# A change to a kernel

A Trainium2 kernel in raw Bass. Each change is traced through the code before it is run; then its result is given, and at the end why.

## The inputs

From the reference program:

~~~python
D_MODEL = 1024
BATCH = 1
SEQ = 256
DEPTH = 2
N_META = 16
GRID_W = 64
GLA_HEADS = 4
GLA_DK = 64
GLA_DV = 128
GLA_KEY = GLA_HEADS * GLA_DK
GLA_VAL = GLA_HEADS * GLA_DV
GLA_RANK = 16
GLA_TAU = 16.0
CHUNK = 64
ATT_HEADS = 8
ATT_KV_HEADS = 2
HEAD_DIM = 64
ATT_Q = ATT_HEADS * HEAD_DIM
ATT_KV = ATT_KV_HEADS * HEAD_DIM
Q_BLOCK = 128
ROPE_THETA = 10000.0
D_FF = 2816
EPS = 1e-6
IN_SIZES = (GLA_KEY, GLA_KEY, GLA_VAL, GLA_VAL, GLA_RANK, GLA_RANK,
            ATT_Q, ATT_KV, ATT_KV, D_MODEL, D_MODEL)
D_IN = sum(IN_SIZES)
SPLIT_POINTS = tuple(int(s) for s in np.cumsum(IN_SIZES)[:-1])
POOL_WINDOWS = (2, 4, 8, 16)
N_POOL_GROUPS = len(POOL_WINDOWS)
POOL_GROUP_DIM = D_MODEL // 8
POOL_DIM = N_POOL_GROUPS * POOL_GROUP_DIM
N_HEADS = D_MODEL // 128
QK_NOPE = 64
QK_ROPE = 32
V_DIM = 64
Q_LORA = 384
KV_LORA = 256
ATTN_DIM = N_HEADS * V_DIM
D_FF_2 = 4 * D_MODEL
N_MOD = 6
IN_SPLITS = (POOL_DIM, Q_LORA, KV_LORA, QK_ROPE, D_MODEL, D_MODEL)
def setup_inputs(seed=0):
    out = dict(first_inputs(seed))
    for name, value in second_inputs(seed + 1).items():
        if name != "x":
            out[name + "_2"] = value
    return out
def setup_inputs(seed=0):
    import zlib
    import numpy as np
    out = dict(_drawn_inputs(seed))
    spreads = {}
    factors = {'gla_b2': 3.128,
     'gla_gn': 6.023,
     'q_norm': 8.0,
     'k_norm': 8.0,
     'b_merge': 8.0,
     'final_norm': 2.754,
     'ln1_g_2': 8.0,
     'ln2_g_2': 4.576,
     'b_ada_2': 2.669,
     'q_norm_g_2': 8.0,
     'kv_norm_g_2': 8.0,
     'pool_scale_2': 8.0,
     'final_g_2': 2.82}
    for name, (base, spread) in spreads.items():
        noise = np.random.default_rng([zlib.crc32(name.encode()), seed]).standard_normal(out[name].shape)
        drawn = base * np.exp(spread * noise) if base else spread * noise
        out[name] = __import__('jax').numpy.asarray(drawn.astype(out[name].dtype))
    for name, factor in factors.items():
        out[name] = (out[name] * factor).astype(out[name].dtype)
    return out
~~~

## The kernel

This version passes the check below. Parts that the changes do not touch are left out, as marked.

~~~python
from collections import namedtuple
from contextlib import ExitStack
import numpy as np
import concourse.bass as bass
from concourse import mybir
F32 = mybir.dt.float32
F32R = mybir.dt.float32r
I32 = mybir.dt.int32
ACT = mybir.ActivationFunctionType
ALU = mybir.AluOpType
AX = mybir.AxisListType.X
P = 128
L = 2
D = 1024
KD = D // P
META = 16
SEQ = 256
T = META + SEQ
N = SEQ
# ... lines 20 to 27 left out
TILES = [(0, META), (META, P), (META + P, P)]
# ... lines 29 to 37 left out
QK = NOPE + ROPE
# ... lines 39 to 42 left out
RAW_W, UNIT_W = 2816, 1408
# ... lines 44 to 46 left out
PAIRS = [q ^ 16 for q in range(32)]
# ... lines 48 to 57 left out
G_FN, G_FG, G_ALL = 0, 8, 16
TA, TB, TN = slice(0, T), slice(META, T), slice(0, N)
# ... lines 60 to 64 left out
def packed(cols):
    return TN if cols == TB else cols
def stream(x, kk, cols):
    if isinstance(x, Lying):
        past = x.at + x.turn * (kk % 2)
        return x.tile[:, kk, cols.start + past:cols.stop + past]
    return x[:, kk, cols]
Lying = namedtuple("Lying", "tile at turn")
FLAT, TURNED, SHIFTED = (32, 0, 0), (0, 0, 32), (24, 56, 0)
PLACE = {("ffn", 0, 0): FLAT, ("mix", 0): FLAT, ("ffn", 0, 1): FLAT, ("ffn", 1, 0): FLAT, ("mix", 1): (40, 8, 0), ("ffn", 1, 1): TURNED,
# ... lines 75 to 77 left out
def streams(c, stage):
    hi, lo = {"h": (c.h_hi, c.h_lo), "a": (c.a_hi, c.a_lo), "b": (c.b_hi, c.b_lo), "y": (c.y_hi, c.y_lo)}.get(stage[0], (c.xn_hi, c.xn_lo))
    at_hi, at_lo, turn = PLACE[stage]
    return Lying(hi, at_hi, turn), Lying(lo, at_lo, turn)
MIX1 = 25
M2_UNITS = ([[1024, 1024]] * 2 + [[1024, 256]] + [[1024, 1024]] * 3 + [[768, 768], [768, 1024]] + [[1024, 1024]] * 3 + [[1024, 512]] + [[1024, 1024]] * 12)
def weight_stream():
    blocks, units, first, at = [], [], {}, 0
# ... lines 86 to 117 left out
BLOCKS, UNITS, FIRST = weight_stream()
# ... lines 119 to 130 left out
    def up(self, name, key=None, by=1):
        self.count[name] += by
        if key is not None:
            assert (name, key) not in self.value, (name, key)
            self.value[name, key] = self.count[name]
        return self.sem[name], by
    def at(self, name, key):
        return self.sem[name], self.known[name, key] if self.known else 1
# ... lines 139 to 141 left out
class Chip:
    def __init__(self, nc, ctx, args):
        self.nc, self.arg = nc, args
        self.bank = [ctx.enter_context(nc.psum_tensor(f"bank{i}", [P, 512], F32)) for i in range(8)]
        place, end = nc.sbuf_base, nc.sbuf_top
        def sb(name, shape, dt=F32, line=64, past=0):
            nonlocal place
            at = (place - past + line - 1) // line * line + past
            place = at + 4 * int(np.prod(shape[1:]))
            assert place <= end, (name, place, end)
            return nc.alloc_sbuf_tensor_at(name, shape, dt, offset=at)
# ... lines 153 to 155 left out
        self.xn_hi, self.xn_lo = streamed("xn", KD)
        self.sumsq, self.sq, self.sq2 = (sb(n, [P, T]) for n in ("sumsq", "sq", "sq2"))
        self.sq_pair = nc.alloc_sbuf_tensor_at("sq_pair", [P, 2, T], F32, offset=place - 4 * 2 * T)
        self.rstd = sb("rstd", [P, T + 2])
        self.full, self.gate = sb("full", [P, 2, T]), sb("gate", [P, 2, T])
        self.raw = [sb("raw_a", [P, RAW_W]), sb("raw_b", [P, RAW_W])]
# ... lines 162 to 167 stand in the diff
        self.vg = sb("vg", [P, G_ALL])
        self.mod_all = sb("mod_all", [P, L, 48])
        self.v2, self.gain = sb("v2", [P, L, V2_ALL]), sb("gain", [P, L, 2, KD])
        self.cos2, self.sin2 = sb("cos2", [P, N]), sb("sin2", [P, N])
        block_start = place
        self.v1, self.bada, self.half = sb("v1", [P, V1_ALL]), sb("bada", [P, L, 48]), sb("half", [P, 20])
        self.att = [sb(f"att{i}", [P, T]) for i in range(4)]
        self.msk = sb("msk", [P, 2, T], I32)
        shared = place
        self.h_hi, self.h_lo = streamed("h", KF)
        self.early = [tuple(h[:, :, :].rearrange("p k t -> p (k t)")[:, at + D * i:at + D * i + D] for h, at in ((self.h_hi, 4976), (self.h_lo, 4944))) for i in range(2)]
        self.c_rows, self.ada_raw = sb("c_rows", [P, D]), sb("ada_raw", [P, 2 * D])
        self.angle, self.turns, self.rest = (sb(n, [96, N]) for n in ("angle", "turns", "rest"))
        self.posi = sb("posi", [96, N], I32)
        ffn_end = place
        place = shared
        self.qa, self.ka = sb("qa", [P, 2, T]), sb("ka", [P, 2, T])
        self.vtok, self.r_act = sb("vtok", [P, 3, 512]), sb("r_act", [P, 4, T])
        self.qb, self.kb, self.kdup = sb("qb", [P, 4, T]), sb("kb", [P, T]), sb("kdup", [P, 2, T])
# ... lines 187 to 190 left out
        self.stat, self.qb_meta = sb("stat", [P, 16]), sb("qb_meta", [P, 4, META])
        reused = place
        self.la = sb("la", [P, 4, T])
        self.e_cum, self.kend_t = sb("e_cum", [P, 2, T]), sb("kend_t", [P, 2, 3, P])
        end_la, place = place, reused
        self.a_hi, self.a_lo = streamed("a", 4)
        place = reused = max(place, end_la, ffn_end)
        self.lr_raw = sb("lr_raw", [P, 256])
        self.lr_both = sb("lr_both", [P, KD, 2 * LR], F32R)
        self.lr_hi, self.lr_lo = self.lr_both[:, :, 0:LR], self.lr_both[:, :, LR:2 * LR]
# ... lines 201 to 207 stand in the diff
        self.y_hi, self.y_lo = streamed("y", KD)
        place = block_start
        shared = place
        self.f_hi, self.f_lo = streamed("f", KF2, N)
        self.xg = sb("xg", [P, KD, N])
        assert place <= end - 8 * N - 64
        place = shared
# ... lines 215 to 220 left out
        latent = place
# ... lines 222 to 231 left out
        place = latent
        self.y2_hi, self.y2_lo = streamed("y2", KD, N)
        cst = self.cst
        self.ident, self.ones, self.eps = cst[:, C_ID:C_ID + P], cst[:, C_ONE:C_ONE + P], cst[:, C_EPS:C_EPS + 1]
        self.is_meta = cst[:, C_META:C_META + 1]
VALUE_TILE_BANKS = [0, 5, 0, 1]
QUERY_BANKS, KEY_BANKS, VALUE_BANKS = [5, 0, 4], [1, 7], [2, 3]
def whole_tile(t):
    return slice(TILES[t][0], TILES[t][0] + P)
# ... lines 241 to 247 left out
    return at if at in (4, 5) else (2, 3, 0, 1)[at - 6] if 5 < at < 10 else at % 4 if at < 22 else (at + 1) % 4
def gate_of(at):
    return at - 10 if at < 12 else at - 14 if at < 22 else at - 15
def f_of(c, n, cols=TN):
    return (c.full, c.gate)[n // 2 % 2][:, n % 2, cols]
ROPE_UNITS = [FIRST["mix2", l] + 5 for l in range(L)]
def weights_of(c, u):
    w = UNITS[u][2]
    if u in ROPE_UNITS:
        both = rope_weights(c, u)
# ... lines 258 to 264 left out
    block, at, w = UNITS[u]
# ... lines 266 to 291 left out
def sync_program(c, k):
# ... lines 293 to 303 left out
    def load(n):
        col, first, count = BLOCKS[n]
# ... lines 306 to 309 left out
        if n == 2:
            for i in range(2):
                half = slice(col + i * D, col + i * D + D)
# ... lines 313 to 324 left out
        at = (f * 12 + j) * 2 * D
# ... lines 326 to 379 left out
def tensor_program(c, k):
    pe, bank, cst = c.nc.tensor, c.bank, c.cst
    free = [[] for _ in range(8)]
    def take(b):
        for name, key in free[b]:
            pe.wait_ge(*k.at(name, key))
        free[b] = []
# ... lines 387 to 399 left out
    def tile(u, b, cols, xh, xl, k_tiles=KD, rows=P):
# ... lines 401 to 423 left out
    def tiles_as_ready(u, b0, cols, xh, xl, stage, lead=None):
# ... lines 425 to 459 left out
    def half_tiles(u, bs, cols, xh, xl, ready=()):
# ... lines 461 to 489 left out
        free[b] = [("rstd", key)]
    def ffn(l, f):
        u, stage, cols = FIRST["gu", l, f], ("ffn", l, f), LIVE[l] if f else TA
        to, (hh, hl) = packed(cols), streams(c, ("h", l, f))
# ... lines 494 to 528 left out
        free[4] = []
# ... lines 530 to 534 left out
    def gla(l):
# ... lines 536 to 549 left out
                    pe.wait_ge(*k.at("tile_a", ("v", l, i)))
# ... lines 551 to 560 left out
        live = LIVE[l]
        for p in range(2):
# ... lines 563 to 565 left out
            def meta(j):
# ... lines 567 to 570 left out
            if live == TA:
                meta(0).then_inc(*k.up("gla_mm", ("meta", l, p)))
# ... lines 573 to 577 left out
            if live == TA:
                pe.wait_ge(*k.at("gla_mm", ("meta", l, p)))
# ... lines 580 to 607 left out
            for b, h, _ in heads:
# ... lines 609 to 611 left out
                free[4] = [("gla_a", ("root", l, h))]
                free[b] = [("gla_v", ("normed", l, h))]
                yield
    def attention(l):
        b_s, b_t, b_o = 5, 6, 7
        live = LIVE[l]
        for j in range(6):
            if j:
                pe.wait_ge(*k.at("att_a", ("square", l, j - 1)))
                take(b_s)
                cols = live if j < 5 else TA
                pe.matmul(bank[b_s][:, cols], cst[:, C_BLK:C_BLK + P], c.sq2[:, cols], start=True, stop=True).then_inc(
                    *k.up("att_mm", ("sum", l, j - 1)))
                free[b_s] = [("att_a", ("root", l, j - 1))]
# ... lines 626 to 651 stand in the diff
                        m = pe.matmul(o[:, 0:META], c.vb[:, t, g * 64:g * 64 + 64], c.lt[:, t, lc:lc + META], start=t == 0, stop=t == 2,
                                      skip_group_check=True)
            m.then_inc(*k.up("att_mm", ("o", l, p)))
            free[b_o] = [("x_lo", ("b", l, p))]
        pe.wait_ge(*k.at("att_v", ("rope", l)))
        if live == TA:
            take(b_s)
# ... lines 659 to 687 stand in the diff
            if j == 0:
                take(5 + t)
            m = pe.transpose(bank[5 + t][:, j * P:(j + 1) * P], c.gates[:, j, whole_tile(t)], c.ident)
        m.then_inc(*k.up("att_mm", ("values", l, j)))
    def values_b_turned(l):
        pe.wait_ge(*k.at("tile_a", ("vbT", l)))
        take(4)
        for t in range(3):
            m = pe.transpose(bank[4][:, t * P:(t + 1) * P], c.gates[:, 15, whole_tile(t)], c.ident)
        m.then_inc(*k.up("att_mm", ("values_b", l)))
        free[4] = [("tile_a", ("vb", l))]
    def mixer(l):
        u0, stage, live = FIRST["mix", l], ("mix", l), LIVE[l]
        leading_units(u0, TA, TA, stage)
        chains = [(3, 6, log_gates(l)), (7, 34, gla(l)), (8, 38, attention(l))]
        for u in range(50):
# ... lines 704 to 709 left out
                free[b] = [("tile_a", ("vT", l, u - 4))]
# ... lines 711 to 714 left out
                free[1] = [("tile_a", ("vbT", l))]
# ... lines 716 to 721 left out
                    free[5] = free[6] = free[7] = [("tile_a", ("v", l, 1))]
            elif u < 42:
                branch_b = u in (38, 39, 40, 41)
                bs = (0, 1) if u % 2 == 0 else (2, 3)
                first = {34: "a", 38: "b"}.get(u)
# ... lines 727 to 773 left out
        free[7] = [("rstd", (name, l))]
    def attention2(l):
        b_t, b_o = 6, 7
        for h in range(MH + 1):
# ... lines 778 to 785 left out
            if h < MH:
                b_s = 4 + h % 2
                if h == 0:
                    pe.wait_ge(*k.at("att_a", ("kr", l)))
                    pe.wait_ge(*k.at("tile_a", ("k", l, 3)))
# ... lines 791 to 793 left out
                    pe.wait_ge(*k.at("tile_a", ("q", l, h // 4)))
# ... lines 795 to 800 left out
            if h > 0 and h % 4 == 0:
# ... lines 802 to 804 left out
                    pe.wait_ge(*k.at("tile_a", ("v2", l, 1)))
                take(b_o)
                for p in range(2):
                    for t in range(2):
                        cs = slice(0, 2 * P) if t == 0 else slice(2 * P, 3 * P)
# ... lines 810 to 833 left out
        free[b] = [("tile_a", ("q", l, part - 1))] if part else [("att_a", ("q", l))]
# ... lines 835 to 847 left out
    def values(u):
        wh, wl = weights(u)
        for t, b in enumerate(VALUE_BANKS):
            take(b)
            cs = slice(t * P, (t + 1) * P)
# ... lines 853 to 867 left out
    def mixer2(l):
# ... lines 869 to 875 left out
        for at in range(47):
# ... lines 877 to 892 left out
                    free[b] = [("tile_a", ("k", l, 2 * i + 1))]
# ... lines 894 to 896 left out
                    free[b] = [("tile_a", ("v2", l, t))]
            elif at == 22:
                pool_project(u, l)
                free[2] = free[3] = [("tile_a", ("pw", l, 3))]
            elif at < 39:
                bs = (0, 1) if at % 2 else (2, 3)
# ... lines 903 to 936 left out
def scalar_program(c, k):
    nc, bank, cst = c.nc, c.bank, c.cst
# ... lines 939 to 954 left out
        act.activation(dst, src, ACT.Ln, bias=c.eps, scale=scale).then_inc(*k.up(line))
        act.wait_ge(*k.newest(line))
        act.activation(dst, dst, ACT.Exp, scale=-0.5).then_inc(*k.up(line, key))
# ... lines 958 to 960 left out
    def square(m, cols, key):
        if m > 2:
            act.wait_ge(*k.at("sums", (key, m - 2)))
        dst = (c.sq, c.sq2)[m % 2][:, 0:cols.stop - cols.start] if m else c.sumsq[:, cols]
        act.activation(dst, c.x[:, m, cols], ACT.Square).then_inc(*k.up("square_a", (key, m)))
    def before_norm(stage, kk, gain, cols, to):
        hi = stream(streams(c, stage)[0], kk, to)
        act.activation(hi, c.x[:, kk, cols], ACT.Copy, scale=gain[:, kk:kk + 1]).then_inc(*k.up("x_hi", ("g", *stage, kk)))
    def normalised(stage, cols, to, held):
# ... lines 970 to 972 left out
        for kk in range(KD):
            f, hi = c.full[:, kk % 2, 0:to.stop - to.start], stream(streams(c, stage)[0], kk, to)
# ... lines 975 to 994 left out
    def shift_column(l, first):
        act.wait_ge(*k.at("mod_v", ("gain", l)))
        hi = streams(c, ("ff" if first else "ln1", l))[0]
# ... lines 998 to 1023 left out
    def ffn(l, f, after):
        u, stage, cols = FIRST["gu", l, f], ("ffn", l, f), LIVE[l] if f else TA
        to = packed(cols)
# ... lines 1027 to 1043 left out
        for g in range(4):
# ... lines 1045 to 1056 left out
            for s in range(4):
                if not (g == 3 and s == 3):
                    split_hi(u + 4)
                if s >= 2:
# ... lines 1061 to 1069 left out
                    else:
# ... lines 1071 to 1075 left out
                        act.activation(c.gate[:, m % 2, 0:N] if m else c.sumsq2[:, :], c.x[:, m, TB], ACT.Square,
                                       scale=c.vg[:, G_FN + m:G_FN + m + 1]).then_inc(*k.up("square_a", ("fn", m)))
# ... lines 1078 to 1094 left out
    def gla(l):
        for i in range(4):
# ... lines 1097 to 1115 left out
            for s, ch in enumerate(order[:n_sums]):
                act.activation(c.states[:, i, s, :], bank[3 if CHUNKS[ch][1] else 2][:, s * P:(s + 1) * P], ACT.Copy, scale=c.decay[:, i, ch:ch + 1]).then_inc(
                    *k.up("gla_a", ("kv", l, i) if s == n_sums - 1 else None))
            yield
        live = LIVE[l]
        def square(h, to=c.sq):
            act.activation(to[:, live], bank[2 + h % 2][:, live], ACT.Square).then_inc(*k.up("gla_a", ("square", l, h)))
        for p in range(2):
# ... lines 1124 to 1137 left out
            for h in (2 * p, 2 * p + 1):
# ... lines 1139 to 1145 left out
                act.activation(stream(streams(c, ("a", l))[0], h, packed(live)), c.full[:, 0, live], ACT.Copy).then_inc(*k.up("x_hi", ("a", l, h)))
                yield
    def attention(l):
        b_s, b_t, b_o = 5, 6, 7
        live = LIVE[l]
        for j in range(6):
            if j:
                act.wait_ge(*k.at("att_mm", ("sum", l, j - 1)))
                if j > 1:
                    act.wait_ge(*k.at("att_v", ("scaled", l, j - 2)))
                cols = live if j < 5 else TA
                inverse_root(c.gate[:, 1, cols], bank[b_s][:, cols], 1.0 / HD, "att_a", ("root", l, j - 1))
            if j < 5:
                if j:
                    act.wait_ge(*k.at("att_mm", ("sum", l, j - 1)))
                act.wait_ge(*k.at("tile_a", ("in", l, 8 + j)))
                act.activation(c.sq2[:, live if j < 4 else TA], c.qb[:, j, live] if j < 4 else c.kb[:, :], ACT.Square).then_inc(*k.up("att_a", ("square", l, j)))
            yield
        yield
        yield
# ... lines 1166 to 1200 stand in the diff
            act.activation(dst, bank[b][rows, cols], ACT.Copy, scale=scale).then_inc(*k.up("tile_a", key))
        else:
            act.activation(dst, bank[b][rows, cols], ACT.Identity, bias=bias).then_inc(*k.up("tile_a", key))
    def heads_out(l, p):
        for h in (2 * p, 2 * p + 1):
            act.wait_ge(*k.at("gla_v", ("gated", l, h)))
            act.activation(stream(streams(c, ("a", l))[0], h, TN), c.full[:, h % 2, TB], ACT.Copy).then_inc(*k.up("x_hi", ("a", l, h)))
    def values_out(l, p):
        hs = slice(2 * p * P, 2 * p * P + 2 * P)
        act.wait_ge(*k.at("att_mm", ("values", l, 2 * p + 1)))
        for t in range(3):
            act.activation(c.vtok[:, t, hs], bank[5 + t][:, hs], ACT.Copy, scale=1.0 if t else c.is_meta).then_inc(
                *k.up("tile_a", ("v", l, p) if t == 2 else None))
    def mixer(l):
        u0, stage, live = FIRST["mix", l], ("mix", l), LIVE[l]
# ... lines 1216 to 1219 left out
        for at in range(50):
# ... lines 1221 to 1224 left out
            elif 4 <= at < 8:
                moved(u, c.gates[:, at - 4, :], VALUE_TILE_BANKS[at - 4], ("vT", l, at - 4))
            elif 8 <= at < 13:
                if at == 9:
                    values_out(l, 1)
                if at < 12:
                    moved(u, c.qb[:, at - 8, live], at % 2, ("in", l, at), cols=live)
                else:
                    moved(u, c.kb[:, :], at % 2, ("in", l, at))
            elif at == 13:
                moved(u, c.gates[:, 15, :], 1, ("vbT", l))
            elif 14 <= at < 18:
# ... lines 1237 to 1243 stand in the diff
                act.activation(c.r_act[:, at - 14, live], bank[at % 2][:, live], ACT.Tanh, scale=0.5).then_inc(*k.up("tile_a", ("tanh_r", l, at - 14)))
            elif at == 19:
                load_table(LN_EXP_SET)
            elif 20 <= at < 34:
                g = c.gates[:, at - 18, live]
                if at < 27:
                    moved(u, g, at % 2, ("in", l, at), bias=c.v1[:, V_BM + at - 18:V_BM + at - 17], cols=live)
                else:
                    if at == 27:
                        if l < L - 1:
                            load_table(EXP_TANH_SET)
                        act.wait_ge(*k.at("tile_v", ("half", l)))
                        act.wait_ge(*k.at("tile_v", ("in", l, 19)))
                        act.wait_ge(*k.at("tile_a", ("in", l, 26)))
                    act.wait_ge(k.sem["unit_done"], u + 1)
                    act.activation(g, bank[at % 2][:, live], ACT.Tanh, bias=c.half[:, at - 18:at - 17], scale=0.5).then_inc(
                        *k.up("tile_a", ("in", l, at)))
                    for m in range(2 * at - 54, min(2 * at - 52, 9)):
                        g = c.gates[:, m, live]
                        act.activation(g, g, ACT.Tanh, scale=0.5).then_inc(*k.up("tile_a"))
                    if at == 33:
                        k.value["tile_a", ("gate", l)] = k.count["tile_a"]
# ... lines 1266 to 1281 left out
            if 38 <= at < 42:
                for m in (2 * at - 76, 2 * at - 75):
                    act.wait_ge(*k.at("tile_v", ("merged", l, m)))
                    act.activation(stream(streams(c, ("y", l))[0], m, packed(live)), c.gates[:, m, live], ACT.Copy, scale=0.5).then_inc(*k.up("x_hi", ("y", l, m)))
    def latent(l, name, n_k, width, src, hi):
# ... lines 1287 to 1292 left out
        for kk in range(n_k):
            act.wait_ge(*k.at("tile_v", (name, l, kk)))
            act.activation(hi[:, kk, :], src[:, kk, :], ACT.Copy).then_inc(*k.up("x_hi", (name, l, kk)))
# ... lines 1296 to 1308 left out
    def attention2(l):
        scale, halves = QK ** -0.5, (slice(0, P), slice(P, 3 * P))
# ... lines 1311 to 1334 left out
        for at in range(47):
# ... lines 1336 to 1348 left out
                    act.activation(t[:, kk, TN], t[:, kk, TN], ACT.Identity, bias=s).then_inc(*k.up("tile_a", (name, l, kk)))
                elif at == 5:
                    act.activation(c.k_rot[RP, :], c.full[0:32, 1, 0:N], ACT.Identity, bias=c.full[0:32, 1, N:N + 1]).then_inc(*k.up("tile_a"))
                    act.activation(c.r_tmp[RP, :], c.full[32:64, 1, 0:N], ACT.Identity, bias=c.full[32:64, 1, N:N + 1]).then_inc(*k.up("tile_a", ("krope", l)))
                elif at < 10:
                    t = c.u_pool[:, at - 6, META:T]
                    act.activation(t, t, ACT.Identity, bias=c.u_pool[:, at - 6, T:T + 1]).then_inc(*k.up("tile_a", ("pool", l, at - 6)))
                else:
                    j = gate_of(at)
                    act.activation(c.gates2[:, j, :], c.gates2[:, j, :], ACT.Tanh, bias=c.gates2_x[:, j, N + 1:N + 2], scale=0.5).then_inc(*k.up("tile_a", ("gate", l, j)))
                if 22 < at < 27:
                    g = at - 23
                    act.wait_ge(*k.at("tile_a", ("pw", l, g)))
# ... lines 1362 to 1375 left out
                                       ACT.Copy).then_inc(*k.up("tile_a", ("q", l, part - 1) if j else None))
# ... lines 1377 to 1381 left out
                                       ACT.Copy).then_inc(*k.up("tile_a", ("k", l, 2 * i + j)))
# ... lines 1383 to 1385 left out
                    act.activation(c.v_tok[:, t, :], bank[b][:, :], ACT.Copy).then_inc(*k.up("tile_a", ("v2", l, t)))
# ... lines 1387 to 1390 left out
                    act.activation(c.p_full[:, g, :], o, ACT.Copy, scale=c.v2[:, l, V_PS + g:V_PS + g + 1]).then_inc(*k.up("tile_a", ("pw", l, g)))
# ... lines 1392 to 1415 left out
            act.activation(f_of(c, n), f_of(c, n), ACT.Relu, bias=f_of(c, n, slice(N, N + 1))).then_inc(*k.up("tile_a", ("relu", l, n)))
# ... lines 1417 to 1447 left out
def vector_program(c, k):
    dve, bank, cst = c.nc.vector, c.bank, c.cst
    def split_lo(u):
        if u >= len(UNITS) or u < k.count["w_lo"]:
            return
        hi, lo = weights_of(c, u)
# ... lines 1454 to 1456 left out
    def low(dst, src, hi, key):
        dve.wait_ge(*k.at("x_hi", key))
        dve.tensor_tensor(dst, src, hi.bitcast(F32), ALU.subtract).then_inc(*k.up("x_lo", key))
# ... lines 1460 to 1504 left out
    def before_norm(stage, kk, gain, cols, to):
        hi, lo = (stream(x, kk, to) for x in streams(c, stage))
# ... lines 1507 to 1517 left out
    def scaled_tile(u, dst, b, key, rows=P):
# ... lines 1519 to 1529 left out
    def shift_column(l, first):
        hi, lo = streams(c, ("ff" if first else "ln1", l))
# ... lines 1532 to 1545 left out
    def in_place(cols, gain, rstd, key, tiles=range(KD)):
# ... lines 1547 to 1576 left out
    def ffn(l, f, after):
        u, stage, cols = FIRST["gu", l, f], ("ffn", l, f), LIVE[l] if f else TA
        to = packed(cols)
        norm_scale(stage, u + 2)
        for i in range(FG):
            for b in range(4):
# ... lines 1583 to 1596 left out
                if b >= 2:
                    hi, lo = (stream(x, 2 * i + j, to) for x in streams(c, ("h", l, f)))
# ... lines 1599 to 1665 left out
    def gla(l):
        dve.wait_ge(*k.at("tile_a", ("qk", l, 3)))
# ... lines 1668 to 1685 left out
        live = LIVE[l]
        for p in range(2):
# ... lines 1688 to 1718 left out
            for h in (2 * p, 2 * p + 1):
# ... lines 1720 to 1729 left out
                hi, lo = (stream(x, h, packed(live)) for x in streams(c, ("a", l)))
                low(lo, f, hi, ("a", l, h))
                yield
    def attention(l):
        b_s, b_t, b_o = 5, 6, 7
        live = LIVE[l]
        def turned(head, cols):
            f = c.full[:, 1, cols]
            dve.wait_ge(*k.newest("att_v"))
            dve.stream_shuffle(f, head, PAIRS).then_inc(*k.up("att_v"))
            dve.wait_ge(*k.newest("att_v"))
            dve.tensor_tensor(f, f, cst[:, C_SIN + cols.start:C_SIN + cols.stop], ALU.mult).then_inc(*k.up("att_v"))
            dve.tensor_tensor(head, head, cst[:, C_COS + cols.start:C_COS + cols.stop], ALU.mult).then_inc(*k.up("att_v"))
            dve.wait_ge(*k.newest("att_v"))
            return f
        for j in range(6):
            if j:
                head, cols, gain = (c.qb[:, j - 1, live], live, V_QN) if j < 5 else (c.kb[:, :], TA, V_KN)
                dve.wait_ge(*k.at("att_a", ("root", l, j - 1)))
                dve.scalar_tensor_tensor(out=head, in0=head, scalar=c.v1[:, gain:gain + 1], in1=c.gate[:, 1, cols], op0=ALU.mult,
                                         op1=ALU.mult).then_inc(*k.up("att_v", ("scaled", l, j - 1)))
                f = turned(head, cols)
                if j < 5:
                    dve.tensor_tensor(head, head, f, ALU.add).then_inc(*k.up("att_v"))
                    if live == TA:
                        dve.wait_ge(*k.newest("att_v"))
                        dve.tensor_copy(c.qb_meta[:, j - 1, :], c.qb[:, j - 1, 0:META]).then_inc(*k.up("att_v"))
# ... lines 1757 to 1794 stand in the diff
        for j in range(2):
            dve.wait_ge(k.sem["unit_done"], u0 + j + 1)
            dve.scalar_tensor_tensor(out=c.qa[:, j, :], in0=bank[j][:, 0:T], scalar=GLA_DK ** -0.5, in1=c.rstd[:, TA], op0=ALU.mult,
                                     op1=ALU.mult).then_inc(*k.up("tile_v", ("qk", l, j)))
        chains = [(3, 6, log_gates(l)), (7, 34, gla(l)), (8, 38, attention(l))]
        for j, first, n in ((0, V_BM, 16), (16, V_GN, 4)):
            dve.tensor_scalar(c.half[:, j:j + n], c.v1[:, first:first + n], 0.5, None, ALU.mult).then_inc(*k.up("tile_v", ("half", l) if j else None))
        for at in range(50):
            u, bs = u0 + at, (0, 1) if at % 2 == 0 else (2, 3)
            finish(chains, at)
            if 14 <= at < 18:
                r = c.r_act[:, at - 14, live]
                dve.wait_ge(*k.at("tile_a", ("tanh_r", l, at - 14)))
                dve.scalar_tensor_tensor(out=r, in0=r, scalar=1.0, in1=bank[at % 2][:, live], op0=ALU.add, op1=ALU.mult).then_inc(
                    *k.up("tile_v", ("in", l, at)))
            elif at in (18, 19):
                j = at - 18
                dve.wait_ge(k.sem["unit_done"], u + 1)
                dve.tensor_scalar(c.gates[:, j, live], bank[j][:, live], c.v1[:, V_BM + j:V_BM + j + 1], None, ALU.add).then_inc(
                    *k.up("tile_v", ("in", l, at)))
            elif 34 <= at < 38:
                dve.wait_ge(*k.at("tile_a", ("gate", l)))
                dve.wait_ge(k.sem["unit_done"], u + 1)
                for m, b in zip((2 * at - 68, 2 * at - 67), bs):
                    g = c.gates[:, m, live]
                    dve.scalar_tensor_tensor(out=g, in0=g, scalar=1.0, in1=bank[b][:, packed(live)], op0=ALU.add, op1=ALU.mult).then_inc(
                        *k.up("tile_v", ("merge", l, at, b)))
            elif 38 <= at < 42:
                dve.wait_ge(k.sem["unit_done"], u + 1)
                for m, b in zip((2 * at - 76, 2 * at - 75), bs):
                    g = c.gates[:, 8 + m, live]
                    dve.scalar_tensor_tensor(out=g, in0=g, scalar=1.0, in1=bank[b][:, packed(live)], op0=ALU.add, op1=ALU.mult).then_inc(
                        *k.up("tile_v", ("merge", l, at, b)))
                dve.wait_ge(*k.newest("tile_v"))
                for m in (2 * at - 76, 2 * at - 75):
                    g = c.gates[:, m, live]
                    dve.tensor_tensor(g, g, c.gates[:, 8 + m, live], ALU.add).then_inc(*k.up("tile_v", ("merged", l, m)))
            elif at >= 42:
                m = at - 42
                dve.wait_ge(k.sem["unit_done"], u + 1)
                dve.tensor_tensor(c.x[:, m, live], c.x[:, m, live], bank[m % 4][:, packed(live)], ALU.add).then_inc(*k.up("tile_v", ("res", l, m)))
# ... lines 1836 to 1839 left out
            if l == L - 1 and at in (21, 25):
                for h in ((at - 21) // 2, (at - 21) // 2 + 1):
                    dve.wait_ge(*k.at("gla_v", ("gated", l, h)))
                    hi, lo = (stream(x, h, TN) for x in streams(c, ("a", l)))
# ... lines 1844 to 1847 left out
            if 38 <= at < 42:
                for m in (2 * at - 76, 2 * at - 75):
                    dve.wait_ge(*k.at("x_hi", ("y", l, m)))
                    hi, lo = (stream(x, m, packed(live)) for x in streams(c, ("y", l)))
# ... lines 1852 to 1862 left out
        dve.wait_ge(*k.at("tile_a", (name, l, n_k - 1)))
# ... lines 1864 to 1871 left out
        dve.wait_ge(*k.at("tile_a", ("krope", l)))
        dve.tensor_tensor(rot, rot, r, ALU.add).then_inc(*k.up("att_v"))
# ... lines 1874 to 1876 left out
        dve.tensor_tensor(r, r, c.sin2[RP, :], ALU.mult).then_inc(*k.up("att_v"))
        dve.tensor_tensor(rot, rot, c.cos2[RP, :], ALU.mult).then_inc(*k.up("att_v"))
        dve.wait_ge(*k.newest("att_v"))
        dve.tensor_tensor(rot, rot, r, ALU.add).then_inc(*k.up("att_v", ("krot", l)))
# ... lines 1881 to 1888 left out
        dve.tensor_tensor(r, r, table(c.sin2), ALU.mult).then_inc(*k.up("att_v"))
        dve.tensor_tensor(q, q, table(c.cos2), ALU.mult).then_inc(*k.up("att_v"))
# ... lines 1891 to 1894 left out
            dve.tensor_tensor(c.q_all[RP, h:h + 5:4, :], q[rows, :, :], r[rows, :, :], ALU.add).then_inc(*k.up("att_v", ("qrope", l, h)))
    def pooled(l):
        for b in (c.u_pool, c.s_pool):
            dve.memset(b[:, :, 0:META], 0.0).then_inc(*k.up("pooled"))
        for at in range(7):
# ... lines 1900 to 1902 left out
            if at in (0, 1, 2, 4):
                g = at - at // 4
                w = POOL_W[g]
                dve.wait_ge(*k.at("tile_a", ("pool", l, g)))
                cur, s, i = c.u_pool[:, g, :], 1, 0
                while s < w:
                    dst = c.s_pool[:, i, :]
# ... lines 1910 to 1920 left out
    def attention2(l):
        scale, halves = QK ** -0.5, (slice(0, P), slice(P, 3 * P))
        for h in range(MH + 1):
            j, st = h % 2, 8 * (h % 4)
            stat = c.stat2[:, st:st + 8]
# ... lines 1926 to 1932 left out
                dve.tensor_scalar(stat[:, 2:4], stat[:, 0:2], -scale, None, ALU.mult).then_inc(*k.up("att_v", ("max2", l, h)))
# ... lines 1934 to 1947 left out
    def mixer2(l):
# ... lines 1949 to 1954 left out
        for at in range(47):
# ... lines 1956 to 1968 left out
            bs = (0, 1) if at % 2 else (2, 3)
# ... lines 1970 to 1973 left out
                dve.wait_ge(*k.at("tile_a", ("gate", l, 15)))
# ... lines 1975 to 2207 left out
~~~

## The check

Each version is built for the chip and then run in the instruction-level simulator with its race detector on. The run must end, and the outputs must be finite and agree with the reference within bounds. A version can fail by a data race, a semaphore race, a deadlock, NaN or inf, wrong values, a read of memory that it has not written, or a refusal by the build. The simulator fills memory that was never written with NaN and refuses most reads of bytes that still belong to an earlier tile.

## Change 1, to the kernel above

~~~diff
--- before.py
+++ after.py
@@ -162,6 +162,7 @@
         self.all_hi = sb("w_hi", [P, 4, UNIT_W], F32R, 256, 192)
         self.vb = nc.alloc_sbuf_tensor_at("vb", [P, 3, P], F32, offset=place - 4 * 3 * P)
         self.lt = nc.alloc_sbuf_tensor_at("lt", [P, 3, P], F32, offset=place - 4 * (UNIT_W + 3 * P))
+        self.v_pair = nc.alloc_sbuf_tensor_at("v_pair", [P, 2, P], F32, offset=place - 4 * (4 * UNIT_W - D))
         self.all_lo = sb("w_lo", [P, 4, UNIT_W], F32R, 256, 192)
         self.w_hi, self.w_lo = ([a[:, u, :] for u in range(4)] for a in (self.all_hi, self.all_lo))
         self.cst = sb("cst", [P, C_ALL])
@@ -201,7 +202,8 @@
         self.lr_rest = sb("lr_rest", [P, T])
         self.w2c, self.w2s, self.lrT = sb("w2c", [98, 512]), sb("w2s", [98, 512], F32R), sb("lrT", [98, T], F32R)
         place = reused
-        self.prob, self.pt = sb("prob", [P, 2, T]), sb("pt", [P, 2, 3, SEQ])
+        self.prob, self.pt = sb("prob", [P, 2, T]), sb("pt", [P, 4, SEQ])
+        self.pt_meta = sb("pt_meta", [P, SEQ])
         place = end - 8 * N - 64
         self.sumsq2, self.rstd2 = sb("sumsq2", [P, N]), sb("rstd2", [P, N])
         place = shared
@@ -626,26 +628,39 @@
             yield
         yield
         yield
-        def turn(step, js, bs):
-            for j, b in zip(js, bs):
+        def turn(step):
+            for j in range(2):
                 pe.wait_ge(*k.at("att_v", ("prob", l, step, j)))
-                take(b)
-                for t in range(3):
-                    m = pe.transpose(bank[b][:, t * P:(t + 1) * P], c.prob[:, j, whole_tile(t)], c.ident)
-                m.then_inc(*k.up("att_mm", ("turned", l, step, j)))
-                free[b] = [("att_a", ("turned", l, step, j))]
+            take(b_o)
+            take(b_s)
+            for j in range(2):
+                for t in range(2):
+                    first = j * META + t * P
+                    pe.transpose(bank[b_o][:, (2 * j + t) * P:(2 * j + t + 1) * P], c.prob[:, j, first:first + P], c.ident)
+            both = c.prob[:, :, :].rearrange("p j t -> p (j t)")[:, N:N + 2 * META]
+            pe.transpose(bank[b_s][0:2 * META, T:T + P], both, c.ident).then_inc(*k.up("att_mm", ("turned", l, step)))
+            free[b_o], free[b_s] = [("att_a", ("turned", l, step))], [("att_v", ("turned", l, step))]
+        def turn_meta():
+            pe.wait_ge(*k.at("att_v", ("prob", l, "meta", 0)))
+            take(b_o)
+            for t in range(3):
+                m = pe.transpose(bank[b_o][:, t * P:(t + 1) * P], c.prob[:, 0, whole_tile(t)], c.ident)
+            m.then_inc(*k.up("att_mm", ("turned", l, "meta")))
+            free[b_o] = [("att_a", ("turned", l, "meta"))]
         def output(p):
             g = p // 2
             if p == 0:
                 pe.wait_ge(*k.at("tile_a", ("vb", l)))
-            for par in range(2):
-                pe.wait_ge(*k.at("att_a", ("turned", l, 2 * p + 1, par)))
+                pe.wait_ge(*k.at("att_v", ("v_pair", l)))
+            pe.wait_ge(*k.at("att_a", ("turned", l, 2 * p + 1)))
+            pe.wait_ge(*k.at("att_v", ("turned", l, 2 * p + 1)))
             take(b_o)
             pair = [(par, bank[b_o][64 * par:64 * par + 64, :], 64 * g + 32 * par + 16 * (p % 2)) for par in range(2)]
-            for t in range(3):
+            for t in range(2):
                 for par, o, _ in pair:
-                    m = pe.matmul(o[:, TB], c.vb[:, t, g * 64:g * 64 + 64], c.pt[:, par, t, :], start=t == 0, stop=t == 2,
-                                  skip_group_check=True)
+                    pe.matmul(o[:, TB], c.vb[:, t + 1, g * 64:g * 64 + 64], c.pt[:, 2 * par + t, :], start=t == 0, stop=False,
+                              skip_group_check=True)
+            m = pe.matmul(bank[b_o][:, TB], c.v_pair[0:2 * META, g, :], c.pt_meta[0:2 * META, :], start=False, stop=True, skip_group_check=True)
             if live == TA:
                 for t in range(3):
                     for _, o, lc in pair:
@@ -659,29 +674,32 @@
             for g in range(2):
                 for par in range(2):
                     r0, hr = 64 * g + 32 * par, slice(64 * par, 64 * par + 64)
-                    m = pe.matmul(bank[b_s][r0:r0 + 32, 0:T], c.qb_meta[hr, 2 * g:2 * g + 2, :].rearrange("p a t -> p (a t)"),
-                                  c.kdup[hr, g, :], start=True, stop=True)
+                    for at, cs in ((0, slice(0, T)),) if par else ((0, slice(N, T)), (META, slice(0, N))):
+                        m = pe.matmul(bank[b_s][r0:r0 + 32, at:at + cs.stop - cs.start], c.qb_meta[hr, 2 * g:2 * g + 2, :].rearrange("p a t -> p (a t)"),
+                                      c.kdup[hr, g, cs], start=True, stop=True)
             m.then_inc(*k.up("att_mm", ("score", l, "meta", 0)))
             free[b_s] = [("att_a", ("exp", l, "meta", 0))]
             yield
-            turn("meta", (0,), (b_t,))
-            yield
-        for step in range(8):
-            p, (c0, n) = step // 2, TILES[1 + step % 2]
-            for b in (b_s, b_t):
-                take(b)
-            for par, b in enumerate((b_s, b_t)):
-                hr = slice(64 * par, 64 * par + 64)
-                pe.matmul(bank[b][:, 0:T], c.qb[hr, p, c0:c0 + n], c.kdup[hr, p // 2, :], start=True, stop=True).then_inc(
-                    *k.up("att_mm", ("score", l, step, par)))
-                free[b] = [("att_a", ("exp", l, step, par))]
+            yield
+        for step in range(9):
+            if step:
+                turn(step - 1)
+            elif live == TA:
+                turn_meta()
+            if step < 8:
+                p, (c0, n) = step // 2, TILES[1 + step % 2]
+                for par, b in enumerate((b_s, b_t)):
+                    if step:
+                        pe.wait_ge(*k.at("att_a", ("exp", l, step - 1, par)))
+                    else:
+                        take(b)
+                    hr = slice(64 * par, 64 * par + 64)
+                    pe.matmul(bank[b][:, 0:T], c.qb[hr, p, c0:c0 + n], c.kdup[hr, p // 2, :], start=True, stop=True).then_inc(
+                        *k.up("att_mm", ("score", l, step, par)))
+            yield
             if step and step % 2 == 0:
-                output(p - 1)
-            yield
-            turn(step, (0, 1), (b_s, b_t))
-            yield
-        output(3)
-        yield
+                output(step // 2 - 1)
+            yield
     def values_turned(l, j):
         pe.wait_ge(*k.at("tile_a", ("vT", l, j)))
         for t in range(3):
@@ -1166,35 +1184,36 @@
         def exp(step, j, b):
             s = c.stat[:, 4 * (2 * (step % 2) + j):4 * (2 * (step % 2) + j) + 4] if step != "meta" else c.stat[:, 0:4]
             act.wait_ge(*k.at("att_v", ("max", l, step, j)))
-            if step != "meta":
-                if step or live == TA and j == 0:
-                    act.wait_ge(*k.at("att_mm", ("turned", l, step - 1 if step else "meta", j)))
+            if step != "meta" and (step or live == TA):
+                act.wait_ge(*k.at("att_mm", ("turned", l, step - 1 if step else "meta")))
             act.activation(c.prob[:, j, :], bank[b][:, 0:T], ACT.Exp, bias=s[:, 1:2], scale=HD ** -0.5, accum_out=s[:, 2:3]).then_inc(
                 *k.up("att_a", ("exp", l, step, j)))
-        def turned(step, j, b, dst):
-            act.wait_ge(*k.at("att_mm", ("turned", l, step, j)))
-            act.activation(dst, bank[b][:, 0:3 * P].rearrange("p (t n) -> p t n", t=3), ACT.Copy).then_inc(
-                *k.up("att_a", ("turned", l, step, j)))
+        def turned(step):
+            act.wait_ge(*k.at("att_mm", ("turned", l, step)))
+            if step == "meta":
+                act.activation(c.lt[:, :, :], bank[b_o][:, 0:3 * P].rearrange("p (t n) -> p t n", t=3), ACT.Copy).then_inc(*k.up("att_a", ("turned", l, step)))
+                return
+            cs = slice(step % 2 * P, step % 2 * P + P)
+            if step > 1 and step % 2 == 0:
+                act.wait_ge(*k.at("att_mm", ("o", l, step // 2 - 1)))
+            act.activation(c.pt[:, :, cs], bank[b_o][:, :].rearrange("p (t n) -> p t n", t=4), ACT.Copy).then_inc(*k.up("att_a", ("turned", l, step)))
         def output(p):
             act.wait_ge(*k.at("att_mm", ("o", l, p)))
             act.activation(stream(streams(c, ("b", l))[0], p, packed(live)), bank[b_o][:, live], ACT.Copy).then_inc(*k.up("x_hi", ("b", l, p)))
         if live == TA:
+            yield
             exp("meta", 0, b_s)
             yield
-            turned("meta", 0, b_t, c.lt[:, :, :])
-            yield
-        for step in range(8):
-            for par, b in enumerate((b_s, b_t)):
-                exp(step, par, b)
+        for step in range(9):
+            if step or live == TA:
+                turned(step - 1 if step else "meta")
+            yield
+            if step < 8:
+                for par, b in enumerate((b_s, b_t)):
+                    exp(step, par, b)
             if step and step % 2 == 0:
                 output(step // 2 - 1)
             yield
-            cs = slice(step % 2 * P, step % 2 * P + P)
-            for par, b in enumerate((b_s, b_t)):
-                turned(step, par, b, c.pt[:, par, :, cs])
-            yield
-        output(3)
-        yield
     def moved(u, dst, b, key, bias=None, scale=1.0, rows=slice(0, P), cols=TA):
         act.wait_ge(k.sem["unit_done"], u + 1)
         if bias is None:
@@ -1237,7 +1256,9 @@
                 if at == 16:
                     act.wait_ge(*k.at("att_mm", ("values_b", l)))
                     act.activation(c.vb[:, 0, :], bank[4][:, 0:P], ACT.Copy, scale=c.is_meta).then_inc(*k.up("tile_a"))
-                    act.activation(c.vb[:, 1:3, :].rearrange("p t n -> p (t n)"), bank[4][:, P:3 * P], ACT.Copy).then_inc(*k.up("tile_a", ("vb", l)))
+                    act.activation(c.vb[:, 1:3, :].rearrange("p t n -> p (t n)"), bank[4][:, P:3 * P], ACT.Copy).then_inc(*k.up("tile_a"))
+                    act.activation(c.v_pair[0:32, :, 0:64], bank[4][0:32, 0:P].rearrange("p (g n) -> p g n", g=2), ACT.Copy,
+                                   scale=c.is_meta[0:32]).then_inc(*k.up("tile_a", ("vb", l)))
                 if at == 14:
                     load_table(EXP_TANH_SET)
                 act.wait_ge(k.sem["unit_done"], u + 1)
@@ -1757,38 +1778,58 @@
             yield
         for g in range(2):
             hr = slice(64 * g, 64 * g + 64)
-            for half in range(2):
-                dve.tensor_tensor(c.kdup[64 * half:64 * half + 64, g, :], c.kb[hr, :], f[hr, :], ALU.add).then_inc(
-                    *k.up("att_v", ("rope", l) if g and half else None))
+            for to, cols in ((0, TB), (N, slice(0, META))):
+                dve.tensor_tensor(c.kdup[0:64, g, to:to + cols.stop - cols.start], c.kb[hr, cols], f[hr, cols], ALU.add).then_inc(*k.up("att_v"))
+            dve.tensor_tensor(c.kdup[64:128, g, :], c.kb[hr, :], f[hr, :], ALU.add).then_inc(*k.up("att_v", ("rope", l) if g else None))
         yield
         yield
-        def softmax(step, js, bs):
-            stats = [c.stat[:, 4 * (2 * (step % 2) + j):4 * (2 * (step % 2) + j) + 4] if step != "meta" else c.stat[:, 0:4] for j in js]
-            for j, b, s in zip(js, bs, stats):
+        def stats(step, j):
+            at = 4 * (2 * (step % 2) + j) if step != "meta" else 0
+            return c.stat[:, at:at + 4]
+        def turned(step):
+            cs = slice(step % 2 * P, step % 2 * P + P)
+            if step > 1 and step % 2 == 0:
+                dve.wait_ge(*k.at("att_mm", ("o", l, step // 2 - 1)))
+            dve.tensor_copy(c.pt_meta[0:2 * META, cs], bank[b_s][0:2 * META, T:T + P]).then_inc(*k.up("att_v", ("turned", l, step)))
+        def maxima(step, js, bs):
+            for j, b in zip(js, bs):
+                s = stats(step, j)
                 dve.wait_ge(*k.at("att_mm", ("score", l, step, j)))
+                if step != "meta" and step and j == 0:
+                    turned(step - 1)
                 dve.reduce_max(s[:, 0:1], bank[b][:, 0:T], AX).then_inc(*k.up("att_v"))
                 dve.wait_ge(*k.newest("att_v"))
                 dve.tensor_scalar(s[:, 1:2], s[:, 0:1], -HD ** -0.5, None, ALU.mult).then_inc(*k.up("att_v", ("max", l, step, j)))
-            for j, s in zip(js, stats):
+        def shares(step, js):
+            for j in js:
+                s = stats(step, j)
                 dve.wait_ge(*k.at("att_a", ("exp", l, step, j)))
                 dve.reciprocal(s[:, 3:4], s[:, 2:3]).then_inc(*k.up("att_v"))
                 dve.wait_ge(*k.newest("att_v"))
                 dve.tensor_scalar(c.prob[:, j, :], c.prob[:, j, :], s[:, 3:4], None, ALU.mult).then_inc(*k.up("att_v", ("prob", l, step, j)))
         if live == TA:
-            softmax("meta", (0,), (b_s,))
-            yield
-            yield
-        for step in range(8):
-            softmax(step, (0, 1), (b_s, b_t))
+            maxima("meta", (0,), (b_s,))
+            yield
+            shares("meta", (0,))
+            yield
+        for step in range(9):
+            if step < 8:
+                maxima(step, (0, 1), (b_s, b_t))
+            else:
+                dve.wait_ge(*k.at("att_mm", ("turned", l, 7)))
+                turned(7)
+            if step == 2:
+                dve.wait_ge(*k.at("tile_a", ("vb", l)))
+                for g in range(2):
+                    dve.stream_shuffle(c.v_pair[0:32, g, 64:128], c.v_pair[0:32, g, 0:64], PAIRS).then_inc(*k.up("att_v", ("v_pair", l) if g else None))
+            yield
+            if step < 8:
+                shares(step, (0, 1))
             if step and step % 2 == 0:
                 p = step // 2 - 1
                 hi, lo = (stream(x, p, packed(live)) for x in streams(c, ("b", l)))
                 low(lo, bank[b_o][:, live], hi, ("b", l, p))
             yield
-            yield
-        hi, lo = (stream(x, 3, packed(live)) for x in streams(c, ("b", l)))
-        low(lo, bank[b_o][:, live], hi, ("b", l, 3))
-        yield
     def mixer(l):
         u0, stage, live = FIRST["mix", l], ("mix", l), LIVE[l]
         normalised(stage, TA, TA, c.v1[:, V_GAIN + 8:V_GAIN + 16], u0 + 2)
~~~

### Trace

1. Hunks in order.
- Allocation: adds `v_pair` [P,2,P] over `w_hi`.
- `pt` becomes [P,4,SEQ], and `pt_meta` [P,SEQ] is added.
- PE: `turn` puts four transposes in bank 7 and a 32-row one in bank 5 columns 272..399. `turn_meta`, a paired meta matmul in `output`, split meta scores and a nine-trip loop are added.
- ACT: `exp`, `turned` and the loop are reshaped. A third copy now carries the `("vb", l)` key.
- DVE: `kdup` rows 0..63 are reordered. `turned`, `maxima`, `shares` and a `stream_shuffle` into `v_pair` are added.

2. `v_pair`: `place` is the end of `w_hi`, and the offset goes back 4·1408−1024 words. That is word 1024 of slot 0, through word 1279. `vb` and `lt` lie at words 1024..1407 of slots 3 and 2. Does a mixer unit reach past word 1024 of slot 0? The mixer's unit widths are left out. A unit of 8 k-tiles by 128 columns is 1024 words, and the printed `M2_UNITS` widths stop at 1024. No printed line overwrites it between at=16 and the last output.

3. `pt` shrinks from 1536 words to 1024, and `pt_meta` adds 256, so the pair stays inside the old extent. The space sum does not grow.

4. Key order. DVE writes `kdup[0:64, g, 0:256]` from `TB` and `kdup[0:64, g, 256:272]` from the meta columns. Rows 64..127 keep meta first. Both inputs of each add, `kb[hr, cols]` and `f[hr, cols]`, start on the same partition. `("rope", l)` sits on the last add, so the in-order count covers all six.

5. Is the 32-column slice right? Flattened, `prob` j=0 occupies 0..271 and j=1 occupies 272..543. `both` takes 256..287: the meta keys of head 0 (256..271), then of head 1 (272..287). Real keys begin at `first = j * META + t * P`: 0 and 128 for j=0, 16 and 144 for j=1. The output [32,128] at columns 272..399 fits in the 512-column bank.

6. Meta queries need natural order for `lt`. For par=0, columns 0..15 come from `kdup[..., 256:272]` and 16..271 from `kdup[..., 0:256]`. Two `start=True` matmuls share one bank and quadrant. The Trainium skill's PSUM page says `first_mm` clears bits and not data; neither matmul is added to afterwards, so both parts survive.

7. Paired values. ACT writes `v_pair[0:32, :, 0:64]` scaled by `is_meta`: rows 0..15 hold values and 16..31 zeros. `PAIRS` is q^16, so columns 64..127 hold zeros in rows 0..15 and the values in 16..31. `pt_meta` rows 0..15 belong to head 0 and 16..31 to head 1. The K=32, M=128 product therefore adds each head's meta share to its own 64 partitions. Only rows 0..31 are read, and all are written first.

8. Accumulation. `start=t == 0` is given once to partitions 0..63 and once to 64..127, over columns 16..271. The last matmul, `start=False`, covers exactly those, with all bits set, so it adds. The later meta-query group clears bits but leaves those columns' data. Correct sums follow.

9. Bank 5 is shared by scores and the meta transpose. Could `turn(step-1)` overwrite live scores? It waits `("prob", l, step, j)` for both heads, after `exp` and `reduce_max` of that step. `take(b_s)` adds the wait for DVE's preceding copy. Score `step` then uses columns 0..271 and leaves the transposed data alone.

10. DVE's `turned(step-1)` has no own wait on the transpose in trips 1..7. It follows `dve.wait_ge(*k.at("att_mm", ("score", l, step, j)))`, a later PE increment of the same semaphore, and the skill's TensorE page states that matmuls complete in order. Trip 8 waits `("turned", l, 7)` explicitly. PE touches bank 5 next only in `turn(step)`, after DVE's prob. ACT's `exp` waits `max`, behind the copy in DVE's FIFO queue.

11. Bank 6 leaves `free[b_t]` empty after step 0. Each next score waits `("exp", l, step - 1, par)`, and after the last one PE has waited `prob` for step 7, head 1. A later taker is ordered by that.

12. Bank 7. From `turn(1)` on, `turn` takes it after ACT's `turned`, or `x_lo` after an output. `output` takes it after ACT's `turned`. ACT's `output` and DVE's `low` are chained by `x_hi`. At step 3, `turn(2)` waits `("b", l, 0)`, issued in DVE's second half of step 2.

13. Buffer reuse. The removed `exp` wait by j is replaced by one on `("turned", l, step-1)`, the last transpose reading either head. `pt` and `pt_meta` are refilled for inner step 2 only after `("o", l, 0)`; inner step 3 writes the other half behind it. The same holds for 4 with o 1 and 6 with o 2. For layer 0, step 0 waits `turned` "meta" before overwriting `prob`. Meta's `stat[:, 0:4]` is reused only after `shares("meta")`.

14. Could the handshakes cycle? First trips, layer 0: PE scores meta; DVE maxima; ACT exp; DVE shares; PE `turn_meta`, score 0; DVE maxima 0; ACT exp 0; DVE shares 0; PE `turn(0)`, score 1. Middle: in step 2, PE runs `turn(1)` and score 2. ACT copies bank 7, DVE copies bank 5 and shuffles, then PE `output(0)` waits those. ACT `exp(2)` and `output(0)` follow, then DVE `low`. Last: `turn(7)`, both copies, `output(3)`, ACT, DVE. Every wait points backward along that order.

15. Yields: each engine spends 6+2, then 2 for layer 0's meta, then 18: 28, against 27 before. How `finish` and the advancing code pace the chains is left out; the chain's window, 8 to 38, holds 30 trips. At one advance per trip DVE's shuffle in layer 1 comes at 20, after ACT's `vb` copy at 16.

16. Operands: the shuffle works on partitions 0..31, DVE's PSUM copy has one PSUM input, and bank 4 is released by `("tile_a", ("vb", l))`, now on the last of the three readers. A left-out line that still used the old four-part `turned` key would fail; no printed line does.

17. Weighing: no fault was followed to a failure. The riskiest new access is the meta transpose sharing bank 5 with the scores. It is closed by `take(b_s)` on DVE's `turned`, plus the score wait ahead of the copy. The remaining risk is the left-out slot widths and chain pacing. The forecast is a pass.

Verdict before the run: it passes the check (chance of passing: 85 in 100).

### Result

The version passed the check. It also gave the right result on a Trainium2 chip.

## Why change 1 passed

A near version failed with a data race:

~~~text
PsumBankConflict: PSUM bank conflict (core 0): Activation READ(bank5) and the earlier PE WRITE(bank5) both use PSUM bank 5, partitions 0-31, and nothing orders them: the earlier instruction is PE instruction #2229 and engine Activation is only synchronized with PE instructions through #2228.
Prior Instruction I-3351 :  PE Matmult wait:S[att_a]>=18 out=[dt.float32@bank5_set:[[512, 128], [1, 272]]] in=[dt.float32@kdup_95_set:[[544, 64], [1, 272]], dt.float32@qb_93_set+144:[[1088, 64], [1, 128]]] start_tensor_calc=True stop_tensor_calc=True tile_size=(64, 128) tile_position=(0, 0)  update:S[att_mm]++1
[cut]
~~~

From that version to this one (the hunks that bear on the fault; one other is left out):

~~~diff
--- before.py
+++ after.py
@@ -640,5 +640,5 @@
             both = c.prob[:, :, :].rearrange("p j t -> p (j t)")[:, N:N + 2 * META]
             pe.transpose(bank[b_s][0:2 * META, T:T + P], both, c.ident).then_inc(*k.up("att_mm", ("turned", l, step)))
-            free[b_o] = free[b_s] = [("att_a", ("turned", l, step))]
+            free[b_o], free[b_s] = [("att_a", ("turned", l, step))], [("att_v", ("turned", l, step))]
         def turn_meta():
             pe.wait_ge(*k.at("att_v", ("prob", l, "meta", 0)))
@@ -1196,6 +1197,5 @@
             if step > 1 and step % 2 == 0:
                 act.wait_ge(*k.at("att_mm", ("o", l, step // 2 - 1)))
-            act.activation(c.pt[:, :, cs], bank[b_o][:, :].rearrange("p (t n) -> p t n", t=4), ACT.Copy).then_inc(*k.up("att_a"))
-            act.activation(c.pt_meta[0:2 * META, cs], bank[b_s][0:2 * META, T:T + P], ACT.Copy).then_inc(*k.up("att_a", ("turned", l, step)))
+            act.activation(c.pt[:, :, cs], bank[b_o][:, :].rearrange("p (t n) -> p t n", t=4), ACT.Copy).then_inc(*k.up("att_a", ("turned", l, step)))
         def output(p):
             act.wait_ge(*k.at("att_mm", ("o", l, p)))
@@ -1787,8 +1787,15 @@
             at = 4 * (2 * (step % 2) + j) if step != "meta" else 0
             return c.stat[:, at:at + 4]
+        def turned(step):
+            cs = slice(step % 2 * P, step % 2 * P + P)
+            if step > 1 and step % 2 == 0:
+                dve.wait_ge(*k.at("att_mm", ("o", l, step // 2 - 1)))
+            dve.tensor_copy(c.pt_meta[0:2 * META, cs], bank[b_s][0:2 * META, T:T + P]).then_inc(*k.up("att_v", ("turned", l, step)))
         def maxima(step, js, bs):
             for j, b in zip(js, bs):
                 s = stats(step, j)
                 dve.wait_ge(*k.at("att_mm", ("score", l, step, j)))
+                if step != "meta" and step and j == 0:
+                    turned(step - 1)
                 dve.reduce_max(s[:, 0:1], bank[b][:, 0:T], AX).then_inc(*k.up("att_v"))
                 dve.wait_ge(*k.newest("att_v"))
@@ -1809,4 +1816,7 @@
             if step < 8:
                 maxima(step, (0, 1), (b_s, b_t))
+            else:
+                dve.wait_ge(*k.at("att_mm", ("turned", l, 7)))
+                turned(7)
             if step == 2:
                 dve.wait_ge(*k.at("tile_a", ("vb", l)))
~~~

The fragile spot is bank 5. The transposed meta block of step − 1 (partitions 0–31, columns 272–399) stays there while PE issues the next score into columns 0–271. That score waits only for `("exp", l, step - 1, par)`, not for the reader of the block.

In the near version Activation read the block with a copy from `bank[b_s][0:2 * META, T:T + P]`, after waiting for the transpose. The message says Activation was ordered only through PE instruction #2228, while PE #2229 wrote bank 5. That write has `qb_93_set+144` and 272 columns, so it is the score of step 1, par 0. The reader is cut from the message; it is likely that copy. Disjoint columns do not help: the rule, in the message and on the Trainium skill's PSUM page, goes by bank and 32 partitions.

Here DVE reads the block, in `turned(step - 1)` placed after `dve.wait_ge(*k.at("att_mm", ("score", l, step, j)))`. Both PE writes are then complete. PE's next write to bank 5 waits for `prob` of that step, which comes after the copy, and `take(b_s)` holds the copy's own key. Activation's `exp` waits for `max`, also after the copy. For step 7 the explicit wait on `("turned", l, 7)` serves, as no score follows.

The trace in hindsight. The forecast was right. Steps 9 and 10 decided it: the score wait ahead of DVE's copy is the line whose lack failed the near version, and step 17 named that bank 5 access as riskiest. Recounted: `v_pair` at words 1024–1279 of slot 0, meta keys at 256–287, six `kdup` adds, 28 yields against 27 in layer 0, and layer 1's shuffle at 20. Step 2 (whether a weight unit reaches slot 0's tail) and step 15 (pacing of the chains) rested on left-out lines, and step 16 on no left-out user of the old key; the pass settles these for the simulator, and the right result on the chip agrees.

To carry over. When a change parks a second result in unused columns of a PSUM bank that another matmul keeps writing, check that the reader of the parked result is ordered against that next write too; disjoint columns in the same bank and 32 partitions still conflict.
